# A change to a kernel

A Trainium2 kernel in raw Bass. Each change is traced through the code before it is run; then its result is given, and at the end why.

## The inputs

From the reference program:

~~~python
D_MODEL = 1024
BATCH = 1
SEQ = 512
DEPTH = 1
CHUNK = 64
Q_BLOCK = 128
EPS = 1e-6
SB_HEADS = 8
SB_HEAD_DIM = 64
SB_WIDTH = SB_HEADS * SB_HEAD_DIM
MLA_HEADS = 8
MLA_NOPE_DIM = 64
MLA_ROPE_DIM = 32
MLA_V_DIM = 64
MLA_Q_LORA = 384
MLA_KV_LORA = 256
MLA_QK_DIM = MLA_NOPE_DIM + MLA_ROPE_DIM
MLA_WIDTH = MLA_HEADS * MLA_V_DIM
ROPE_THETA = 10000.0
N_BRANCH = 2
IN_SPLIT_SIZES = (SB_WIDTH, SB_WIDTH, SB_WIDTH, SB_WIDTH,
                  MLA_Q_LORA, MLA_KV_LORA, MLA_ROPE_DIM, MLA_WIDTH,
                  N_BRANCH * D_MODEL)
IN_COLS = sum(IN_SPLIT_SIZES)
DEPTH_2 = 2
N_MIXERS = 2
N_HEADS = 16
HEAD_DIM = D_MODEL // N_HEADS
CONV_WIDTH = 3
D_FF = 4 * D_MODEL
PLE_DIM = 256
N_ATTN = (DEPTH_2 + 1) // 2
N_CONV = DEPTH_2 // 2
RMS_EPS = 1e-6
NEG_INF = -1e30
_drawn_inputs = setup_inputs
def setup_inputs(seed=0):
    out = dict(first_inputs(seed))
    for name, value in second_inputs(seed + 1).items():
        if name != "x":
            out[name + "_2"] = value
    return out
def setup_inputs(seed=0):
    import zlib
    import numpy as np
    out = dict(_drawn_inputs(seed))
    spreads = {}
    factors = {'norm_in_g': 8.0, 'b_gate': 5.283, 'q_norm_g': 8.0, 'kv_norm_g': 8.0, 'norm_f_g': 4.138}
    for name, (base, spread) in spreads.items():
        noise = np.random.default_rng([zlib.crc32(name.encode()), seed]).standard_normal(out[name].shape)
        drawn = base * np.exp(spread * noise) if base else spread * noise
        out[name] = __import__('jax').numpy.asarray(drawn.astype(out[name].dtype))
    for name, factor in factors.items():
        out[name] = (out[name] * factor).astype(out[name].dtype)
    return out
~~~

## The kernel

This version passes the check below. Parts that the changes do not touch are left out, as marked.

~~~python
from contextlib import ExitStack
import concourse.bass as bass
import numpy as np
from concourse import mybir
F32 = mybir.dt.float32
F32R = mybir.dt.float32r
ALU = mybir.AluOpType
ACT = mybir.ActivationFunctionType
AX = mybir.AxisListType.X
P = 128
S = 512
D = 1024
KT = D // P
TT = S // P
HD = 64
SB_HEADS = MLA_HEADS = 8
FOX_HEADS = 16
QK = 96
# ... lines 19 to 26 left out
UNIT = 2048
# ... lines 28 to 38 left out
    cols, width = const_offsets()
# ... lines 40 to 80 left out
        self.first = {}
        self.tile = []
        self.end = []
# ... lines 84 to 100 left out
class Place:
    def __init__(self, tab, name, j, i=0, per=0, passes=1, ahead=0):
        assert per % 2 == 0
        self.tab, self.i, self.per, self.passes = tab, i, per, passes
        self.at = tab.first[name] + j + ahead
        self.slot = self.at % 2
        self.exists = self.at < tab.count
        self.u = self.at + per * i
    @property
    def filler(self):
        return isinstance(self.u, int) and self.tab.filler[self.u]
    @property
    def split_cols(self):
        return slice(UNIT // 2, UNIT) if self.filler else slice(0, UNIT)
    @property
    def raw_cols(self):
        return slice(0, UNIT // 2) if self.filler else slice(0, UNIT)
    def column(self, column, v):
        step = 0
        if self.passes > 1 and self.per:
            step = column[v + self.per] - column[v]
            assert all(column[v + self.per * n] == column[v] + step * n for n in range(self.passes))
        return column[v] + step * self.i
    @property
    def landed(self):
        return self.column(self.tab.landed, self.at)
    @property
    def tile(self):
        return self.column(self.tab.tile, self.at)
    @property
    def bank(self):
        assert self.passes == 1 or not self.per or (self.tab.tile[self.at + self.per] - self.tab.tile[self.at]) % 4 == 0
        return self.tab.tile[self.at] % 4
    @property
    def freed(self):
        if self.at < 2:
            return None
        return self.tab.end[self.at - 2] if self.passes == 1 else self.column(self.tab.tile, self.at - 1)
    @property
    def half_freed(self):
        return self.tab.end[self.at - (4 if self.tab.filler[self.at - 2] else 2)]
# ... lines 142 to 149 left out
def hybrid_block_kernel(nc, ins, out):
    tab = UnitTable()
    ccols, cwidth = const_offsets()
    ctx = ExitStack()
    with ctx:
        def sb(name, shape, dt=F32):
# ... lines 156 to 160 left out
        act_a = sb("act_a", [P, 2, KT, S], F32R)
        act_b = sb("act_b", [P, 2, KT, S], F32R)
# ... lines 163 to 174 left out
        tmp = sb("tmp", [P, 4, S])
# ... lines 176 to 186 left out
        banks = [ctx.enter_context(nc.psum_tensor(f"bank{i}", [P, S], F32)) for i in range(8)]
# ... lines 188 to 197 left out
        def wt(i):
            return work[:, bass.ds(i * S, S)]
# ... lines 200 to 211 left out
        tile_done = sem("tile_done")
        tile_read = sem("tile_read")
# ... lines 214 to 227 left out
        silu_done = sem("silu_done")
        gate_out = sem("gate_out")
# ... lines 230 to 239 left out
        pad_zero = sem("pad_zero")
# ... lines 241 to 246 left out
        rope_spread = sem("rope_spread")
# ... lines 248 to 260 left out
        ATT = {}
        for kind in ("sb", "mla", "fox"):
            ATT[kind] = {n: sem(f"{kind}_{n}") for n in (
# ... lines 264 to 275 left out
        STARTS_FREE = {"sb": ("summed", "out", "gathered"),
                       "mla": ("scores", "out", "gathered"),
                       "fox": ("scores", "out", "gathered")}
        HI_STEPS = {"sb": (3, 5), "mla": (3, 3), "fox": (4, 6)}
        def qk_main(a):
# ... lines 281 to 287 stand in the diff
        PE_LAST = ("z0 z1 z2 t0 z3 t1 z4 t2 z5 t3 z6 g0 t4 v0 z7 g1 t5 t6 g2 t7 v1",
                   "z0 z1 z2 t0 z3 g3 t1 z4 t2 z5 g4 t3 z6 t4 v0 z7 g5 t5 t6 g6 t7 v1")
        ACT_LAST = ("e0 e1 s1 e2 p0 e3 w0 o0 p1 e4 o1 p2 e5 o2 p3 e6 s2 p4 e7 p5 o3 p6 p7",
# ... lines 291 to 297 stand in the diff
        Y_SB, Y_GATE0, Y_GATE1 = 0, 16, 8
        LATENTS = (28, 29, 30, 31, 8)
        BESIDE = {"sb": "gate0", "mla": "gate1", "fox": "fox_qk_next"}
        BESIDE_PASSES = {"mla": MLA_HEADS // 4, "fox": FOX_HEADS // 4 - 1}
# ... lines 302 to 310 left out
        def head_values(kind, i, hh):
            width = (FOX_HEADS if kind == "fox" else SB_HEADS) * HD
            v = work[:, TILES[kind]["v"] * S:TILES[kind]["v"] * S + TT * width].rearrange("p (a n) -> p a n", a=TT)
            return v[:, :, bass.ds(2 * HD * i + hh * HD, HD)]
# ... lines 315 to 322 stand in the diff
        HALVED = {"mlp0": (0, 1), "ple_gate0": (0, 1), "conv_in": (1,), "mlp1": (0, 1), "ple_gate1": (0, 1)}
        POOL_ADDS = range(1, 4)
        NORM_ORDER = "m0 a0 m1 m2 l0 m3 l1 m4 l2 a4 l3 w0 m5 a5 l4 m6 a6 l5 m7 a7 l6 l7 w1"
# ... lines 326 to 330 left out
        def stick_hi(act, A, h, r, offset):
# ... lines 332 to 337 left out
            nc.scalar.activation(act_b[:, 0, kt, valid(kt)], tmp[:, kt, valid(kt)], ACT.Copy).then_inc(A["part_hi"], 1)
        @block.sync
        def _(sp):
            def load(pl, dst, src, first=True):
# ... lines 342 to 344 left out
                sp.dma_start(dst, src).then_inc(raw_landed[pl.slot], 16)
# ... lines 346 to 370 left out
            sp.dma_start(wf_raw[:, :].rearrange("p (k n) -> p k n", k=KT),
                         attn_in[:, :, 3 * D:3 * D + FOX_HEADS]).then_inc(late_landed, 16)
# ... lines 373 to 389 left out
            o_sb = by_k(ins["w_o_sb"][0])
# ... lines 391 to 398 left out
                sp.wait_ge(tile_read, tab.end[tab.first["o_sb"] + 1])
# ... lines 400 to 403 left out
            for j in range(2):
                pl = Place(tab, "q_up", j)
                for h in range(4):
                    src = q_up[:, :, QK * (4 * j + h):QK * (4 * j + h + 1)]
# ... lines 408 to 414 left out
            kv_up = ins["w_kv_up"][0].rearrange("(k p) n -> p k n", p=P)
# ... lines 416 to 419 left out
            o_mla = by_k(ins["w_o_mla"][0])
# ... lines 421 to 441 left out
            def embed_gate(layer):
                gate = by_k(ins["w_ple_gate_2"][layer])
# ... lines 444 to 474 left out
            def conv_source(i, j):
                part, half = j % 3, j // 3
# ... lines 477 to 484 left out
            for a in range(TT):
                for half in range(2) if a == TT - 1 else (slice(None),):
                    cols = half if a < TT - 1 else slice(half * D // 2, (half + 1) * D // 2)
                    sp.wait_ge(out_tile, 2 * a + (2 if a < TT - 1 else half + 1))
                    sp.dma_start(out[0, a * P:(a + 1) * P, cols], token_major(OUT_X)[:, a, cols]).then_inc(out_saved, 16)
            sp.wait_ge(out_saved, 16 * (TT + 1))
        @block.tensor
        def _(pe):
            n = Steps()
            def weights(pl, hl, a, b):
                return wsp[:, pl.slot, hl, a:b]
            def bank(pl, m):
                return banks[(pl.bank + m) % 4]
            def empty(tile, m=0):
                if not isinstance(tile, int) or tile + m >= 4:
                    pe.wait_ge(tile_read, tile + m - 3)
            def three(dst, w, a, first, last, done=None):
                nc.tensor.matmul(dst, w[0], a[0], start=first, stop=False)
                nc.tensor.matmul(dst, w[0], a[1], start=False, stop=False)
                mm = nc.tensor.matmul(dst, w[1], a[0], start=False, stop=last)
                if done is not None:
                    mm.then_inc(done, 1)
            def unit(pl, k_tiles, width, m_tiles, x, ready=None, by_tile=False, start=0, whole=None, first_m=0, late=None):
                pe.wait_ge(w_split, pl.u + 1)
                end = whole or k_tiles
                order = [(k, m) for k in range(start, k_tiles) for m in range(first_m, m_tiles)]
                if by_tile:
                    order.sort(key=lambda km: km[1])
                for k, m in order:
                    if late and (k, m) == order[-2]:
                        late()
                    if ready and m == 0:
                        pe.wait_ge(ready[0], ready[1] + k + 1)
                    if k == 0:
                        empty(pl.tile, m)
                    c = k * width + m * P
                    three(bank(pl, m)[:, :], [weights(pl, hl, c, c + P) for hl in (0, 1)],
                          [x(hl, k) for hl in (0, 1)], k == 0, k == end - 1, tile_done if k == end - 1 else None)
            def first_units(name, ready, j=0):
# ... lines 524 to 526 left out
                for part, (pl, half) in enumerate(((a, 0), (b, 0), (a, 1), (b, 1))):
                    if part in halved:
                        pe.wait_ge(half_split, halves - len(halved) + (1 if pl is b else 2))
                    elif not half or part - 2 in halved:
                        pe.wait_ge(w_split, pl.u + 1)
# ... lines 532 to 540 stand in the diff
                            c = k * 256 + m * P
                            three(bank(pl, m)[:, :], [weights(pl, hl, c, c + P) for hl in (0, 1)],
                                  [from_a(hl, k) for hl in (0, 1)], k == 0, k == KT - 1,
                                  tile_done if k == KT - 1 else None)
            def beside(pl, share, read=None, ready=None):
# ... lines 546 to 548 left out
                if ready:
                    pe.wait_ge(ready, share + 1)
                for m in range(2):
                    c = share * 256 + m * P
# ... lines 553 to 564 stand in the diff
                return act_a[:, hl, k, :]
# ... lines 566 to 572 stand in the diff
                        unit(Place(tab, name, j, i, 2, passes), KT, 256, 2, x, ready if j == 0 else None, by_tile=j == 1)
# ... lines 574 to 577 left out
            def statistics(tiles):
                sum_over_features(tiles, tiles).then_inc(stat_done, 1)
                n.add("stat")
# ... lines 581 to 604 left out
            for r, rows in ((0, 120), (1, 37)):
                nc.tensor.transpose(banks[tile % 4][:, 0:rows], vec_raw[0:rows, r, :], ident[0:rows, 0:rows])\
                    .then_inc(tile_done, 1)
                tile += 1
            pe.wait_ge(x_landed, 16)
            for k in range(KT):
# ... lines 611 to 614 left out
                tr.then_inc(tile_done, 1)
# ... lines 616 to 619 left out
            for j in range(2):
                pl = Place(tab, "sb_v", j)
                unit_tokens(pl, KT, from_a, 256, lambda hl, k: weights(pl, hl, k * 256, (k + 1) * 256))
            for j in range(2):
                unit(Place(tab, "sb_gate", j), KT, 256, 2, from_a)
            A = ATT["sb"]
            pe.wait_ge(pad_zero, 1)
            pe.wait_ge(const_split, CONST_SPLITS)
            with pe.Fori(0, SB_HEADS // 2) as i:
                for hh in range(2):
# ... lines 630 to 636 stand in the diff
                              [qk(hl)[0:HD, c:S] for hl in (0, 1)], True, last, done)
# ... lines 638 to 673 left out
            pe.wait_ge(A["o_ready"], SB_HEADS // 2)
            statistics(3)
            unit(Place(tab, "o_sb", 0), 4, 512, 4, upper_b, by_tile=True)
            statistics(2)
            unit(Place(tab, "o_sb", 1), 4, 512, 4, upper_b, by_tile=True)
            for j in range(2):
                unit(Place(tab, "q_up", j), 3, 512, 4, from_b, (c_ready, 0) if j == 0 else None, by_tile=True)
            pl = Place(tab, "kv_up", 0)
            pe.wait_ge(w_split, pl.u + 1)
# ... lines 683 to 703 stand in the diff
                    dst = banks[s % 3][:, 0:cols]
# ... lines 705 to 729 left out
                def two_pairs(i, orders=(PE_ORDER, PE_ORDER)):
                    for a in range(2):
                        for what, s in steps(orders[a]):
                            if what != "g":
                                {"z": scores, "t": turn, "v": values}[what](2 * i + a, s)
                            elif orders is PE_LAST:
                                beside(Place(tab, "fox_out", 0), s, tab.extra["fox_out"], A["o_ready"])
                            else:
                                beside(Place(tab, BESIDE[kind], a, i, 2, passes), s)
                passes = BESIDE_PASSES[kind]
# ... lines 740 to 750 stand in the diff
            first_units("fox_qk", n["in"])
            n.add("in", KT)
            tile = tab.extra["fox_v"]
            empty(tile)
            for k in range(KT):
# ... lines 756 to 765 stand in the diff
                tile = tab.extra[name]
                pe.wait_ge(p_landed, 16 * (layer + 1))
                for k in range(2):
# ... lines 769 to 771 left out
                        tr = nc.tensor.transpose(banks[tile % 4][:, a * P:(a + 1) * P], work[:, c:c + P], ident)
# ... lines 773 to 779 stand in the diff
                    project_normed(name, x, ready)
# ... lines 781 to 793 left out
            def mlp(layer):
# ... lines 795 to 798 left out
                def chunk(i, first=False, last=False):
                    if first:
                        first_units(name, base)
                    for j in range(2 if first else 0, 8):
# ... lines 803 to 805 left out
                        else:
                            unit(pl, KT, 256, 2, from_b, (hid_ready, hid + KT * i) if j == 4 else None,
                                 by_tile=last and j == 7, late=begin_statistics if last and j == 7 else None)
# ... lines 809 to 875 left out
        def _(act):
            n = Steps()
            def table(name):
                nc.scalar.preload_act_table_set(name)
            def split(pl):
# ... lines 881 to 883 left out
                if pl.freed is not None:
                    act.wait_ge(tile_done, pl.freed)
                nc.scalar.activation(wsp[:, pl.slot, 0, pl.split_cols], raw[:, pl.slot, pl.raw_cols], ACT.Copy)\
                    .then_inc(w_hi, 1)
            def split_half(name, j, half):
                pl = Place(tab, name, j)
                cols = slice(half * UNIT // 2, (half + 1) * UNIT // 2)
                act.wait_ge(raw_landed[pl.slot], pl.landed)
                act.wait_ge(tile_done, pl.freed if half else pl.half_freed)
                nc.scalar.activation(wsp[:, pl.slot, 0, cols], raw[:, pl.slot, cols], ACT.Copy)\
                    .then_inc(w_hi if half else half_hi, 1)
            def ahead(name, j, i=0, per=0, passes=1):
                split(Place(tab, name, j, i, per, passes, ahead=1))
            def square(src, k, parity):
                if not isinstance(k, int) or k >= 2:
                    act.wait_ge(sq_added, n["added"] + k - 1)
                nc.scalar.activation(sq[:, parity, :], src, ACT.Square).then_inc(sq_done, 1)
# ... lines 901 to 903 left out
            def norm_input(gain, order, following=None, meanwhile=None):
                base, x0 = n["in"], n["x"]
                for what, k in steps(order):
                    if what == "h":
                        if order is FIRST_ORDER:
                            act.wait_ge(tile_read, 2 + k + 1)
                        else:
                            act.wait_ge(x_ready, x0 + k + 1)
# ... lines 912 to 931 left out
            def squares_of(name, tiles_at, following=None, split_before=0):
                for j in range(4):
# ... lines 934 to 936 left out
                    for m in range(2):
                        if j == 3 and m == 1 and following:
                            split_half(following, 1, 0)
                        act.wait_ge(tile_read, pl.tile + m + 1)
# ... lines 941 to 950 stand in the diff
            norm_input(G_IN, FIRST_ORDER, following="sb_qk")
            ahead("sb_qk", 1)
            make_rstd(rstd[:, :], D)
            for j in range(2, 4):
# ... lines 955 to 973 stand in the diff
                q, k = (head_rows(kind, which, i, hh) for which in "qk")
                scale = SCALE[kind]
                if moved(kind, hh):
                    at = sum(HI_STEPS[kind]) * i + HI_STEPS[kind][0]
                    act.wait_ge(A["staged"], 3 * (2 * i + 1))
                    nc.scalar.activation(moved_rows("q"), q, ACT.Copy, scale=scale).then_inc(A["stage_hi"], 1)
                    nc.scalar.activation(moved_rows("k"), k, ACT.Copy).then_inc(A["stage_hi"], 1)
                    act.wait_ge(A["stage_hi"], at + 2)
                    q, k, scale = moved_rows("q"), moved_rows("k"), 1.0
                nc.scalar.activation(qk(0)[0:rows, :], q, ACT.Copy, scale=scale).then_inc(A["stage_hi"], 1)
                nc.scalar.activation(qk(2)[0:rows, :], k, ACT.Copy).then_inc(A["stage_hi"], 1)
                if not first:
                    act.wait_ge(A["out"], FREE + 2 * i + hh - 1)
                if kind == "fox":
# ... lines 988 to 995 stand in the diff
                    for r, kt in enumerate(reversed(range(TT))):
# ... lines 997 to 1009 left out
                    for r, kt in enumerate(reversed(range(TT))):
                        act.wait_ge(A["summed"], FREE + 4 * h + r + 1)
                        nc.scalar.activation(tmp[:, kt, valid(kt)], banks[kt][:, valid(kt)], ACT.Exp).then_inc(A["w_exp"], 1)
# ... lines 1013 to 1019 stand in the diff
            def output_hi(kind, k):
                act.wait_ge(ATT[kind]["gathered"], FREE + 2 * k + 2)
                nc.scalar.activation(out_parts(kind, 0, k), output_tile(kind, k), ACT.Copy).then_inc(ATT[kind]["o_hi"], 1)
# ... lines 1023 to 1026 left out
            for k in range(5):
                act.wait_ge(tile_read, latents + k + 1)
# ... lines 1029 to 1034 stand in the diff
                nc.scalar.activation(dst, wt(LATENTS[k]), ACT.Copy).then_inc(c_hi, 1)
            table("sigmoid_and_others")
            for k in range(4):
                nc.scalar.activation(wt(Y_GATE0 + k), wt(Y_GATE0 + k), ACT.Sigmoid, bias=col(G_BGATE + k))\
# ... lines 1039 to 1045 stand in the diff
            for m in range(4):
                nc.scalar.activation(wt(11 + m), wt(TILES["mla"]["gate"] + m), ACT.Sigmoid).then_inc(gate_out, 1)
# ... lines 1048 to 1052 left out
            for j in range(2):
                ahead("q_up", j)
# ... lines 1055 to 1068 stand in the diff
                    j = s % TT
                    act.wait_ge(A["negmax"], 8 * i + s + 1)
                    nc.scalar.activation(tmp[:, s % 4, 0:(j + 1) * P], banks[s % 3][:, 0:(j + 1) * P], ACT.Exp,
                                         bias=negmax[:, s:s + 1], accum_out=rowsum[:, s:s + 1]).then_inc(A["exp"], 1)
                def turned_hi(i, s):
# ... lines 1074 to 1077 left out
                    src = banks[3 + s % 2][:, 0:(j + 1) * P].rearrange("p (b n) -> p b n", b=j + 1)
                    nc.scalar.activation(act_b[:, 0, 0:j + 1, j * P:(j + 1) * P], src, ACT.Copy).then_inc(A["pt_hi"], 1)
                def two_pairs(i, orders=(ACT_ORDER, ACT_ORDER), last=False):
                    for a in range(2):
                        pair = 2 * i + a
                        for what, s in steps(orders[a]):
                            if what == "s":
                                if not (last and a == 1 and s == 2):
                                    stage(kind, pair + s // 2, s % 2)
                            elif what == "w" and orders is ACT_LAST:
                                ahead("fox_out", 0)
                            elif what == "w":
                                ahead(BESIDE[kind], a, i, 2, passes)
                            elif what == "o":
                                output_hi(kind, s)
# ... lines 1093 to 1106 stand in the diff
            for k in range(KT):
                nc.scalar.activation(wt(Y_GATE1 + k), wt(Y_GATE1 + k), ACT.Sigmoid, bias=col(G_BGATE + KT + k))\
                    .then_inc(branch_gate, 1)
            ahead("o_mla", 1)
            for k in range(KT):
                act.wait_ge(gate_merge, k + 1)
                nc.scalar.activation(act_a[:, 0, k, :], wt(Y_SB + k), ACT.Copy).then_inc(merged_hi, 1)
# ... lines 1114 to 1122 left out
            act.wait_ge(forget_log, 1)
# ... lines 1124 to 1130 stand in the diff
                pl = Place(tab, name, 0)
                for m in (m0, m0 + 1):
                    act.wait_ge(tile_done, pl.tile + m + 1)
                    nc.scalar.activation(wt(4 * j + m), banks[(pl.bank + m) % 4][:, :], ACT.Copy).then_inc(tile_read, 1)
# ... lines 1135 to 1262 left out
        def _(dve):
# ... lines 1264 to 1268 left out
            def split(pl):
# ... lines 1270 to 1272 left out
                cols = pl.split_cols
                V.tensor_tensor(wsp[:, pl.slot, 1, cols], raw[:, pl.slot, pl.raw_cols], wsp[:, pl.slot, 0, cols].bitcast(F32),
                                ALU.subtract).then_inc(w_split, 1)
            def split_half(name, j, half):
                pl = Place(tab, name, j)
                cols = slice(half * UNIT // 2, (half + 1) * UNIT // 2)
# ... lines 1279 to 1281 left out
            def ahead(name, j, i=0, per=0, passes=1):
                split(Place(tab, name, j, i, per, passes, ahead=1))
# ... lines 1284 to 1289 left out
            def scaled(dst, pl, m=0):
                V.tensor_tensor(dst, done(pl, m)[:, :], rstd[:, :], ALU.mult).then_inc(tile_read, 1)
# ... lines 1292 to 1334 left out
            def values_out(name, j, at, width, i=0, per=0, passes=1):
                pl = Place(tab, name, j, i, per, passes)
                ahead(name, j, i, per, passes)
                for a in range(TT):
                    c = at * S + a * width + 256 * j
                    V.tensor_scalar(work[:, bass.ds(c + 256 * per * i, 256)], done(pl, a)[:, 0:256],
                                    rstd_tok[:, a:a + 1], None, ALU.mult).then_inc(tile_read, 1)
# ... lines 1342 to 1347 left out
            for mark, (kind, what) in enumerate(marks):
                V.memset(free_mark[:, mark:mark + 1], 0.0).then_inc(ATT[kind][what], FREE)
            tile = tab.extra["sb_qk"]
            for at, width in ((0, 120), (120, 37)):
                dve.wait_ge(tile_done, tile + 1)
                V.tensor_copy(gains[:, at:at + width], banks[tile % 4][:, 0:width]).then_inc(tile_read, 1)
                tile += 1
            for k in range(KT):
                dve.wait_ge(tile_done, tile + 1)
# ... lines 1357 to 1365 left out
            for dst, src in ((identr[:, :], ident), (trir[:, :], rest["tri"]), (negonesr[:, :], rest["negones"]),
                             (maskr[:, 0, :], rest["foxmask"]), (maskr[:, 1, :], rest["mlamask"]),
                             (maskr[:, 2, :], rest["sbmask"])):
                V.tensor_copy(dst, src).then_inc(const_split, 1)
# ... lines 1370 to 1384 left out
            for j in range(2):
                values_out("sb_v", j, TILES["sb"]["v"], SB_HEADS * HD)
# ... lines 1387 to 1402 stand in the diff
                q, k = (head_rows(kind, which, i, hh) for which in "qk")
                scale = SCALE[kind]
                if moved(kind, hh):
                    q, k, scale = moved_rows("q"), moved_rows("k"), None
                dve.wait_ge(A["stage_hi"], end - before_v - 1)
                low(qk(1)[0:rows, :], q, qk(0)[0:rows, :], A["staged"], scale)
                dve.wait_ge(A["stage_hi"], end - before_v)
# ... lines 1410 to 1420 stand in the diff
                rows = slice(hh * HD, (hh + 1) * HD)
                src, dst = banks[4 + hh if kind == "sb" else 5][0:HD, :], output_tile(kind, i)[rows, :]
                if kind == "fox":
                    V.tensor_scalar(dst, src, 1.0, None, ALU.mult).then_inc(A["gathered"], 1)
                else:
                    V.tensor_tensor(dst, src, wt(TILES[kind]["gate"] + i)[rows, :], ALU.mult).then_inc(A["gathered"], 1)
            def output_lo(kind, k):
                dve.wait_ge(ATT[kind]["o_hi"], k + 1)
# ... lines 1429 to 1437 stand in the diff
                    def part_lo(r, offset):
# ... lines 1439 to 1469 left out
                    pl = Place(tab, BESIDE["sb"], hh, i, 2, SB_HEADS // 2)
# ... lines 1471 to 1477 stand in the diff
            for k in range(SB_HEADS // 2):
# ... lines 1479 to 1515 left out
            for j in range(2):
# ... lines 1517 to 1519 left out
                for m in range(4):
                    dst = wt(TILES["mla"]["q"] + 4 * j + m)
                    bank, part = done(pl, m), tmp[64:96, m % 2, :]
                    V.tensor_tensor(dst[0:96, :], bank[0:96, :], rope[0:96, :], ALU.mult).then_inc(dve_step, 1)
                    if 4 * j + m > 1:
                        dve.wait_ge(q_rotated, 4 * j + m - 1)
                    V.tensor_tensor(part, bank[96:128, :], rope[96:128, :], ALU.mult).then_inc(tile_read, 1)
                    dve.wait_ge(dve_step, n.add("step"))
                    dve.wait_ge(tile_read, pl.tile + m + 1)
                    V.tensor_tensor(dst[64:96, :], dst[64:96, :], part, ALU.add).then_inc(q_rotated, 1)
            def softmax_attention(kind, heads):
# ... lines 1531 to 1540 left out
                def turned_lo(i, s):
                    j = s % TT
                    dve.wait_ge(A["pt_hi"], 8 * i + s + 1)
                    src = banks[3 + s % 2][:, 0:(j + 1) * P].rearrange("p (b n) -> p b n", b=j + 1)
# ... lines 1545 to 1550 left out
                def two_pairs(i, orders=(DVE_ORDER, DVE_ORDER), last=False):
                    for a in range(2):
                        pair = 2 * i + a
                        for what, s in steps(orders[a]):
                            if what == "s":
                                if not (last and a == 1 and s == 2):
                                    stage(kind, pair + s // 2, s % 2)
                            elif what == "g":
                                gather(kind, pair, s)
                            elif what == "x":
                                unit_out(i, a, s)
                            elif what == "o":
                                output_lo(kind, s)
# ... lines 1564 to 1579 stand in the diff
                low(act_a[:, 1, k, :], wt(Y_SB + k), act_a[:, 0, k, :], merged)
# ... lines 1581 to 1601 left out
            dve.wait_ge(tile_read, tab.end[tab.first["w_out"] + 3])
# ... lines 1603 to 1617 left out
            tile = tab.extra["fox_v"]
            f, t, total = (tmp[0:FOX_HEADS, a, :] for a in range(3))
            dve.wait_ge(tile_done, tile + 1)
            V.tensor_tensor(f, banks[tile % 4][0:FOX_HEADS, :], rstd[0:FOX_HEADS, :], ALU.mult).then_inc(tile_read, 1)
# ... lines 1622 to 1630 left out
            hi = decay_row[0:FOX_HEADS, 0, :].bitcast(F32)
# ... lines 1632 to 1642 stand in the diff
                for k in range(2):
                    dve.wait_ge(tile_done, tile + k + 1)
# ... lines 1645 to 1649 left out
                for j in range(4):
# ... lines 1651 to 1653 left out
                    for m in range(2):
                        if j == 3 and m == 1:
                            split_half(f"mlp{layer}", 1, 0)
                        if layer == 0 and j == 0:
                            dve.wait_ge(tile_done, pl.tile + m + 1)
                            src = banks[6 + m]
                        else:
                            src = done(pl, m)
                        V.tensor_copy(wt(8 + 2 * j + m), src[:, :]).then_inc(tile_read, 1)
# ... lines 1663 to 1746 left out
            for j in range(12):
# ... lines 1748 to 1753 left out
                part, pair = j % 3, j // 3
# ... lines 1755 to 1887 left out
~~~

## The check

Each version is built for the chip and then run in the instruction-level simulator with its race detector on. The run must end, and the outputs must be finite and agree with the reference within bounds. A version can fail by a data race, a semaphore race, a deadlock, NaN or inf, wrong values, a read of memory that it has not written, or a refusal by the build. The simulator fills memory that was never written with NaN and refuses most reads of bytes that still belong to an earlier tile.

## Change 1, to the kernel above

~~~diff
--- before.py
+++ after.py
@@ -281,7 +281,8 @@
             return head_qk[:, a, :]
         def qk_spare(a):
             return act_b[:, a // 2, 4 + a % 2, :]
-        QK_PARTS = (qk_main, qk_spare)
+        def qk_parts(kind, hh):
+            return (qk_main, qk_spare)[hh ^ (kind == "mla")]
         PE_ORDER = "z0 z1 z2 g0 t0 z3 g1 t1 z4 g2 t2 z5 g3 t3 z6 g4 t4 v0 z7 g5 t5 t6 g6 t7 g7 v1"
         ACT_ORDER = "e0 s1 e1 e2 p0 e3 p1 e4 p2 e5 p3 e6 s2 p4 e7 p5 w0 p6 p7"
         DVE_ORDER = "m0 m1 n0 s1 m2 n1 p0 m3 n2 p1 m4 n3 p2 m5 n4 p3 m6 n5 n6 m7 p4 g0 n7 p5 s2 p6 p7 x0 x1 g1"
@@ -291,7 +292,9 @@
                     "e0 e1 s1 e2 p0 e3 p1 o4 e4 p2 e5 o5 p3 e6 p4 o6 e7 p5 p6 p7")
         DVE_LAST = ("m0 m1 n0 n1 m2 s1 m3 p0 n2 o0 p1 m4 n3 m5 o1 p2 n4 p3 n5 o2 m6 n6 m7 p4 g0 n7 p5 s2 o3 p6 p7 g1",
                     "m0 m1 n0 n1 m2 s1 m3 p0 n2 p1 o4 m4 n3 m5 p2 n4 o5 p3 n5 m6 n6 m7 p4 g0 o6 n7 p5 p6 p7 g1")
-        EARLY_OUT = 7
+        ACT_MLA_LAST = "e0 s1 e1 e2 p0 e3 p1 e4 p2 e5 p3 e6 p4 e7 p5 w0 o0 o1 p6 p7 o2"
+        DVE_MLA_LAST = "m0 m1 n0 s1 m2 n1 p0 m3 n2 p1 m4 n3 p2 m5 n4 p3 m6 n5 n6 m7 p4 g0 n7 p5 o0 p6 o1 p7 x0 x1 o2 g1"
+        EARLY_OUT = {"mla": 3, "fox": 7}
         def steps(order):
             return [(w[0], int(w[1:])) for w in order.split()]
         TILES = {"sb": dict(q=0, k=4, v=8, gate=12), "mla": dict(q=8, k=16, v=28, gate=24), "fox": dict(q=0, k=8, v=16)}
@@ -315,8 +318,9 @@
         decay_parts = ssum[0:48, :]
         def output_tile(kind, i):
             return wt(TILES[kind]["k"] + 2 * i if kind == "mla" else TILES[kind]["q"] + i)
+        UPPER = (6, 7, 4, 5)
         def out_parts(kind, hl, k):
-            return act_a[:, hl, k, :] if kind == "fox" else act_b[:, hl, 4 + k, :]
+            return act_a[:, hl, k, :] if kind == "fox" else act_b[:, hl, UPPER[k], :]
         FIRST_ORDER = "h0 h1 h2 u0 h3 h4 u1 h5 h6 h7 q0 q1 q2 q3 q4 q5 q6 q7"
         FOX_ORDER = "h0 u1 h1 h2 q0 h3 q1 h4 q2 h5 q3 h6 q4 h7 q5 q6 q7"
         HI_ORDER = "h0 h1 e0 h2 h3 w0 q0 q1 h4 w1 h5 q2 q3 h6 q4 h7 q5 q6 q7"
@@ -532,9 +536,9 @@
                     if not half:
                         for m in range(2):
                             empty(pl.tile, m)
-                    if part == 3:
-                        statistics(KT)
                     for k in range(half * KT // 2, (half + 1) * KT // 2):
+                        if part == 3 and k == KT // 2 + 1:
+                            statistics(KT)
                         if pl is a:
                             pe.wait_ge(in_ready, ready + k + 1)
                         for m in range(2):
@@ -553,12 +557,12 @@
                     three(banks[6 + m][:, :], [weights(pl, hl, c, c + P) for hl in (0, 1)],
                           [from_a(hl, share) for hl in (0, 1)], share == 0, share == KT - 1,
                           tile_done if share == KT - 1 else None)
-            def unit_tokens(pl, k_tiles, x, cols, rhs, skip=0):
+            def unit_tokens(pl, k_tiles, x, cols, rhs):
                 pe.wait_ge(w_split, pl.u + 1)
                 for a in range(TT):
-                    empty(pl.tile, skip + a)
+                    empty(pl.tile, a)
                     for k in range(k_tiles):
-                        three(bank(pl, skip + a)[:, 0:cols], [x(hl, k)[:, a * P:(a + 1) * P] for hl in (0, 1)],
+                        three(bank(pl, a)[:, 0:cols], [x(hl, k)[:, a * P:(a + 1) * P] for hl in (0, 1)],
                               [rhs(hl, k) for hl in (0, 1)], k == 0, k == k_tiles - 1,
                               tile_done if k == k_tiles - 1 else None)
             def from_a(hl, k):
@@ -566,7 +570,7 @@
             def from_b(hl, k):
                 return act_b[:, hl, k, :]
             def upper_b(hl, k):
-                return act_b[:, hl, 4 + k, :]
+                return act_b[:, hl, UPPER[k], :]
             def project(name, passes, x, ready=None, first=0):
                 with pe.Fori(first, passes) as i:
                     for j in range(2):
@@ -630,7 +634,7 @@
                     h = 2 * i + hh
                     pl = Place(tab, BESIDE["sb"], hh, i, 2, SB_HEADS // 2)
                     pe.wait_ge(A["staged"], 3 * h + 3)
-                    qk = QK_PARTS[hh]
+                    qk = qk_parts("sb", hh)
                     def scores(kt, last, done=None):
                         c = min(kt * P, S - 2 * P)
                         three(banks[kt][:, c:S], [qk(2 + hl)[0:HD, kt * P:(kt + 1) * P] for hl in (0, 1)],
@@ -683,21 +687,21 @@
             pe.wait_ge(c_ready, 5)
             def kv_latents(hl, k):
                 return head_qk[:, 2 * hl + k, :]
+            def v_cols(hl, k):
+                return weights(pl, hl, k * 1024, (k + 1) * 1024).rearrange("p (h c) -> p h c", h=8)[:, :, HD:P]
+            unit_tokens(pl, 2, kv_latents, S, v_cols)
             for h in range(MLA_HEADS):
-                empty(pl.tile, h)
+                empty(pl.tile, TT + h)
                 for k in range(2):
                     c = k * 1024 + h * P
-                    three(bank(pl, h)[0:HD, :], [weights(pl, hl, c, c + HD) for hl in (0, 1)],
+                    three(bank(pl, TT + h)[0:HD, :], [weights(pl, hl, c, c + HD) for hl in (0, 1)],
                           [kv_latents(hl, k) for hl in (0, 1)], k == 0, k == 1, tile_done if k == 1 else None)
-            def v_cols(hl, k):
-                return weights(pl, hl, k * 1024, (k + 1) * 1024).rearrange("p (h c) -> p h c", h=8)[:, :, HD:P]
-            unit_tokens(pl, 2, kv_latents, S, v_cols, skip=MLA_HEADS)
             def softmax_attention(kind, heads, width):
                 A = ATT[kind]
                 mask = maskr[:, MASK[kind], :]
                 def scores(i, s):
                     hh, j = divmod(s, TT)
-                    qk = QK_PARTS[hh]
+                    qk = qk_parts(kind, hh)
                     if j == 0:
                         pe.wait_ge(A["staged"], 3 * (2 * i + hh) + 3)
                     cols = max((j + 1) * P, 2 * P)
@@ -740,11 +744,11 @@
                 with pe.Fori(0, heads // 4 - 1) as i:
                     two_pairs(i)
                 two_pairs(heads // 4 - 1, *([PE_LAST] if kind == "fox" else []))
+            pe.wait_ge(tile_read, tab.end[tab.first["kv_up"]])
             pe.wait_ge(pad_zero, 2)
             softmax_attention("mla", MLA_HEADS, QK)
-            pe.wait_ge(ATT["mla"]["o_ready"], MLA_HEADS // 2)
             for j in range(2):
-                unit(Place(tab, "o_mla", j), 4, 512, 4, upper_b, by_tile=j == 1)
+                unit(Place(tab, "o_mla", j), 4, 512, 4, upper_b, (ATT["mla"]["o_ready"], 0) if j == 0 else None, by_tile=j == 1)
             project_normed("w_out", from_a, (merged, 0))
             end_statistics()
             n.add("in", KT)
@@ -756,10 +760,10 @@
                 three(banks[tile % 4][0:FOX_HEADS, :], [wf[:, hl, k, :] for hl in (0, 1)],
                       [from_a(hl, k) for hl in (0, 1)], k == 0, k == KT - 1, tile_done if k == KT - 1 else None)
             turn_rstd()
-            with pe.Fori(0, 2) as i:
-                for j in range(2):
-                    pl = Place(tab, "fox_v", j, i, 2, 2)
-                    unit_tokens(pl, KT, from_a, 256, lambda hl, k: weights(pl, hl, k * 256, (k + 1) * 256))
+            for j in range(4):
+                pl = Place(tab, "fox_v", j)
+                unit_tokens(pl, KT, from_a, 256, lambda hl, k: weights(pl, hl, k * 256, (k + 1) * 256))
+            pe.wait_ge(tile_read, tab.end[tab.first["fox_v"] + 3])
             pe.wait_ge(pad_zero, 3)
             softmax_attention("fox", FOX_HEADS, HD)
             def mixer_out(name, layer, x, ready):
@@ -773,7 +777,7 @@
                     tr.then_inc(tile_done, 1)
                     tile += 1
                 if layer == 0:
-                    for share in range(EARLY_OUT, KT):
+                    for share in range(EARLY_OUT["fox"], KT):
                         beside(Place(tab, name, 0), share, ready=ready[0])
                     project_normed(name, x, first=1)
                 else:
@@ -941,10 +945,6 @@
                         k = 2 * j + m
                         square(wt(tiles_at + k), k, (n["squares"] + k) % 2)
                 squared(KT, last=True)
-            def splits(name, passes, per=2):
-                with act.Fori(0, passes) as i:
-                    for j in range(per):
-                        ahead(name, j, i, per, passes)
             table("natural_log_exp_and_others")
             act.wait_ge(prologue_ready, 1)
             act.wait_ge(tile_read, 2)
@@ -955,19 +955,9 @@
                 ahead("sb_qk", j)
             for j in range(2):
                 ahead("sb_v", j)
-            table("sigmoid_and_others")
-            for j in range(2):
-                ahead("sb_gate", j)
-                pl = Place(tab, "sb_gate", j)
-                for m in range(2):
-                    act.wait_ge(tile_read, pl.tile + m + 1)
-                    if j:
-                        act.wait_ge(silu_done, m + 1)
-                    nc.scalar.activation(tmp[:, m, :], wt(TILES["sb"]["gate"] + 2 * j + m), ACT.Sigmoid).then_inc(gate_out, 1)
-            table("natural_log_exp_and_others")
             def stage(kind, i, hh, first=False):
                 A = ATT[kind]
-                qk = QK_PARTS[hh]
+                qk = qk_parts(kind, hh)
                 rows = QK if kind == "mla" else HD
                 if not first:
                     act.wait_ge(A["summed" if kind == "sb" else "scores"], FREE + TT * (2 * i + hh - 1))
@@ -988,8 +978,20 @@
                     pick = consts[0:48, bass.ds(ccols["sel"].start + 2 * i + hh, 1)]
                     nc.scalar.activation(decay_row[:, hh, :], decay_parts, ACT.Copy, scale=pick).then_inc(A["stage_hi"], 1)
                 nc.scalar.activation(head_v[:, hh, 0, :, :], head_values(kind, i, hh), ACT.Copy).then_inc(A["stage_hi"], 1)
+            table("sigmoid_and_others")
+            for j in range(2):
+                ahead("sb_gate", j)
+                if j == 0:
+                    act.wait_ge(tile_read, tab.end[tab.first["sb_v"] + 1])
+                    stage("sb", 0, 0, first=True)
+                pl = Place(tab, "sb_gate", j)
+                for m in range(2):
+                    act.wait_ge(tile_read, pl.tile + m + 1)
+                    if j:
+                        act.wait_ge(silu_done, m + 1)
+                    nc.scalar.activation(tmp[:, m, :], wt(TILES["sb"]["gate"] + 2 * j + m), ACT.Sigmoid).then_inc(gate_out, 1)
+            table("natural_log_exp_and_others")
             A = ATT["sb"]
-            act.wait_ge(tile_read, tab.end[tab.first["sb_v"] + 1])
             def stick_pair(i, last=False):
                 for hh in range(2):
                     h = 2 * i + hh
@@ -1013,7 +1015,6 @@
                         if r:
                             stick_hi(act, A, h, r - 1, TT)
                     stick_hi(act, A, h, TT - 1, TT)
-            stage("sb", 0, 0, first=True)
             with act.Fori(0, SB_HEADS // 2 - 1) as i:
                 stick_pair(i)
             stick_pair(SB_HEADS // 2 - 1, last=True)
@@ -1029,6 +1030,7 @@
                 square(wt(LATENTS[k]), k, (n["squares"] + k) % 2)
             squared(5)
             make_rstd(wt(9), Q_LORA)
+            ahead("o_sb", 0)
             def latent_hi(k):
                 act.wait_ge(c_normed, k + 1)
                 dst = act_b[:, 0, k, :] if k < 3 else head_qk[:, k - 3, :]
@@ -1039,7 +1041,6 @@
                     .then_inc(branch_gate, 1)
             for k in range(3):
                 latent_hi(k)
-            ahead("o_sb", 0)
             for k in range(4, KT):
                 nc.scalar.activation(wt(Y_GATE0 + k), wt(Y_GATE0 + k), ACT.Sigmoid, bias=col(G_BGATE + k))\
                     .then_inc(branch_gate, 1)
@@ -1055,14 +1056,18 @@
             ahead("kv_up", 0)
             pl = Place(tab, "kv_up", 0)
             act.wait_ge(tile_read, pl.tile)
-            for h in range(MLA_HEADS + TT):
-                act.wait_ge(tile_done, pl.tile + h + 1)
-                bank = banks[(pl.bank + h) % 4]
-                if h < MLA_HEADS:
-                    dst, src = wt(TILES["mla"]["k"] + h)[0:HD, :], bank[0:HD, :]
+            for m in range(TT + MLA_HEADS):
+                act.wait_ge(tile_done, pl.tile + m + 1)
+                bank = banks[(pl.bank + m) % 4]
+                if m < TT:
+                    dst, src = wt(TILES["mla"]["v"] + m), bank[:, :]
                 else:
-                    dst, src = wt(TILES["mla"]["v"] + h - MLA_HEADS), bank[:, :]
+                    dst, src = wt(TILES["mla"]["k"] + m - TT)[0:HD, :], bank[0:HD, :]
                 nc.scalar.activation(dst, src, ACT.Copy).then_inc(tile_read, 1)
+                if m == TT + 1:
+                    act.wait_ge(tile_read, pl.tile + TT + 1)
+                    act.wait_ge(rope_spread, 16 * MLA_HEADS)
+                    stage("mla", 0, 0, first=True)
             def softmax_attention(kind, heads):
                 A = ATT[kind]
                 def exponentials(i, s):
@@ -1093,14 +1098,12 @@
                             else:
                                 {"e": exponentials, "p": turned_hi}[what](pair, s)
                 passes = BESIDE_PASSES[kind]
-                stage(kind, 0, 0, first=True)
                 with act.Fori(0, heads // 4 - 1) as i:
                     two_pairs(i)
-                two_pairs(heads // 4 - 1, *([ACT_LAST] if kind == "fox" else []), last=True)
-                for k in range(EARLY_OUT if kind == "fox" else 0, heads // 2):
+                two_pairs(heads // 4 - 1, ACT_LAST if kind == "fox" else (ACT_ORDER, ACT_MLA_LAST), last=True)
+                for k in range(EARLY_OUT[kind], heads // 2):
                     output_hi(kind, k)
             act.wait_ge(tile_read, tab.end[tab.first["kv_up"]])
-            act.wait_ge(rope_spread, 16 * MLA_HEADS)
             softmax_attention("mla", MLA_HEADS)
             ahead("o_mla", 0)
             table("sigmoid_and_others")
@@ -1124,7 +1127,11 @@
             nc.scalar.activation(f, f, ACT.Ln, bias=1.0).then_inc(forget_log, 1)
             act.wait_ge(decay_done, 2)
             nc.scalar.activation(decay_row[0:FOX_HEADS, 0, :], tmp[0:FOX_HEADS, 2, :], ACT.Copy).then_inc(forget_log, 1)
-            splits("fox_v", 2)
+            for j in range(4):
+                ahead("fox_v", j)
+                if j == 2:
+                    act.wait_ge(tile_read, tab.end[tab.first["fox_v"]])
+                    stage("fox", 0, 0, first=True)
             act.wait_ge(tile_read, tab.end[tab.first["fox_v"] + 3])
             softmax_attention("fox", FOX_HEADS)
             def embed_out(name, j, m0):
@@ -1387,16 +1394,9 @@
             def silu(at, sigmoid):
                 dve.wait_ge(gate_out, n.add("gate"))
                 V.tensor_tensor(wt(at), wt(at), sigmoid, ALU.mult).then_inc(silu_done, 1)
-            for j in range(2):
-                pl = Place(tab, "sb_gate", j)
-                ahead("sb_gate", j)
-                for m in range(2):
-                    scaled(wt(TILES["sb"]["gate"] + 2 * j + m), pl, m)
-                for m in range(2):
-                    silu(TILES["sb"]["gate"] + 2 * j + m, tmp[:, m, :])
             def stage(kind, i, hh):
                 A = ATT[kind]
-                qk = QK_PARTS[hh]
+                qk = qk_parts(kind, hh)
                 rows = QK if kind == "mla" else HD
                 end = sum(HI_STEPS[kind]) * i + sum(HI_STEPS[kind][0:hh + 1])
                 before_v = 2 if kind == "fox" else 1
@@ -1410,11 +1410,22 @@
                 low(qk(3)[0:rows, :], k, qk(2)[0:rows, :], A["staged"])
                 dve.wait_ge(A["stage_hi"], end)
                 low(head_v[:, hh, 1, :, :], head_values(kind, i, hh), head_v[:, hh, 0, :, :], A["staged"])
+            def clear_padding():
+                V.memset(act_b[:, 0:2, TT - 1, 2 * P:3 * P].bitcast(F32), 0.0).then_inc(pad_zero, 1)
+            for j in range(2):
+                pl = Place(tab, "sb_gate", j)
+                ahead("sb_gate", j)
+                if j == 0:
+                    clear_padding()
+                    dve.wait_ge(tile_read, tab.end[tab.first["sb_v"] + 1])
+                    stage("sb", 0, 0)
+                for m in range(2):
+                    scaled(wt(TILES["sb"]["gate"] + 2 * j + m), pl, m)
+                for m in range(2):
+                    silu(TILES["sb"]["gate"] + 2 * j + m, tmp[:, m, :])
             def beside_out(dst, pl, m):
                 dve.wait_ge(tile_done, pl.tile + m + 1)
                 V.tensor_tensor(dst, banks[6 + m][:, :], rstd[:, :], ALU.mult).then_inc(tile_read, 1)
-            def clear_padding():
-                V.memset(act_b[:, 0:2, TT - 1, 2 * P:3 * P].bitcast(F32), 0.0).then_inc(pad_zero, 1)
             def gather(kind, i, hh):
                 A = ATT[kind]
                 dve.wait_ge(A["out"], FREE + 2 * i + hh + 1)
@@ -1429,9 +1440,7 @@
                 low(out_parts(kind, 1, k), output_tile(kind, k), out_parts(kind, 0, k), ATT[kind]["o_ready"])
             A = ATT["sb"]
             dve.wait_ge(stash_saved, 16)
-            clear_padding()
             dve.wait_ge(silu_done, 4)
-            dve.wait_ge(tile_read, tab.end[tab.first["sb_v"] + 1])
             def stick_pair(i, last=False):
                 for hh in range(2):
                     h = 2 * i + hh
@@ -1471,7 +1480,6 @@
                     for m in range(2):
                         beside_out(wt(16 + 4 * i + 2 * hh + m), pl, m)
                     gather("sb", i, hh)
-            stage("sb", 0, 0)
             with dve.Fori(0, SB_HEADS // 2 - 1) as i:
                 stick_pair(i)
             stick_pair(SB_HEADS // 2 - 1, last=True)
@@ -1564,16 +1572,17 @@
                             else:
                                 {"m": maxima, "n": normalize, "p": turned_lo}[what](pair, s)
                 passes = BESIDE_PASSES[kind]
-                stage(kind, 0, 0)
                 with dve.Fori(0, heads // 4 - 1) as i:
                     two_pairs(i)
-                two_pairs(heads // 4 - 1, *([DVE_LAST] if kind == "fox" else []), last=True)
-                for k in range(EARLY_OUT if kind == "fox" else 0, heads // 2):
+                two_pairs(heads // 4 - 1, DVE_LAST if kind == "fox" else (DVE_ORDER, DVE_MLA_LAST), last=True)
+                for k in range(EARLY_OUT[kind], heads // 2):
                     output_lo(kind, k)
                 dve.wait_ge(w_split, tab.first[BESIDE[kind]] + 2 * passes + (2 if kind == "fox" else 1))
+            clear_padding()
             dve.wait_ge(rope_spread, 16 * MLA_HEADS)
+            dve.wait_ge(tile_read, Place(tab, "kv_up", 0).tile + TT + 1)
+            stage("mla", 0, 0)
             dve.wait_ge(tile_read, tab.end[tab.first["kv_up"]])
-            clear_padding()
             softmax_attention("mla", MLA_HEADS)
             def merged_lo(k):
                 dve.wait_ge(merged_hi, k + 1)
@@ -1632,11 +1641,13 @@
             V.tensor_copy(decay_parts[0:FOX_HEADS, :], hi).then_inc(dve_step, 1)
             n.add("step")
             chain(V.tensor_tensor(decay_parts[32:32 + FOX_HEADS, :], total, hi, ALU.subtract))
-            with dve.Fori(0, 2) as i:
-                for j in range(2):
-                    values_out("fox_v", j, 16, FOX_HEADS * HD, i, 2, 2)
+            clear_padding()
+            for j in range(4):
+                values_out("fox_v", j, 16, FOX_HEADS * HD)
+                if j == 2:
+                    dve.wait_ge(tile_read, tab.end[tab.first["fox_v"]])
+                    stage("fox", 0, 0)
             dve.wait_ge(tile_read, tab.end[tab.first["fox_v"] + 3])
-            clear_padding()
             softmax_attention("fox", FOX_HEADS)
             def mixer_end(name, layer):
                 tile = tab.extra[name]
~~~

### Trace

1. The hunks, in order.
- `QK_PARTS` becomes `qk_parts(kind, hh)`: mla swaps `head_qk` and act_b slots 4,5.
- New mla-last orders, and `EARLY_OUT = {"mla": 3, "fox": 7}`.
- `UPPER = (6, 7, 4, 5)` in `out_parts` and `upper_b`.
- `first_units`: `statistics(KT)` moves into part 3, at k == 5.
- `unit_tokens` loses `skip`; kv_up computes four v tiles, then eight k tiles.
- PE gains tile_read waits before the mla and fox attention; o_mla waits on `o_ready` per k.
- fox_v is unrolled to four static units on PE, ACT and DVE; `splits` is deleted.
- The first `stage` of sb, mla and fox moves ahead of the end of the preceding projection on ACT and DVE.
- `clear_padding` moves earlier three times; ACT's `ahead("o_sb", 0)` moves earlier.

2. Is the mla parity swap sound? Head 0 now writes `act_b[:, a // 2, 4 + a % 2, :]`, while `kv_latents` reads `head_qk`. PE's earlier reader of slots 4,5 is o_sb through `upper_b`, before q_up and kv_up in PE order. ACT stages only after `tile_done` of kv_up tile 5. q_up reads slots 0..2. Head 1 goes to `head_qk`; ACT and DVE both wait `tile_read >= tab.end[kv_up]` before `softmax_attention`, so the latents have been read. In later heads the wait `FREE + TT * (2 * i + hh - 1)` covers heads up to h-2, the previous user of the same buffer under either parity. Closed.

3. kv_up with tile base T. v: m = 0..3 in all four banks, rhs width 8 × 64 = 512, one bank. k: m = 4..11, rows 0:64. `empty(pl.tile, TT + h)` at h=0 waits tile_read >= T+1, the read of m=0 from that bank. ACT copies in the same order: m < 4 to wt(28+m), then wt(16+m-4). Wt 28..31 held latents, but PE waited `c_ready` 5 before the first kv_up matmul, so the DVE and ACT reads precede. Total 12, as before. Closed.

4. Early mla stage. At m == 5 ACT has issued six copies and waits T+5: four v tiles and head 0's k. Rows 64:96 come from `rope_spread`, waited in full. Could the spread depend on later ACT work? SP's wait `tile_read, tab.end[tab.first["o_sb"] + 1]` is printed before q_up's loads; the spreading lines are left out and are unchanged.
Is q of head 0 complete? ACT waited tile_read >= T, and DVE at q tile 7 waits `q_rotated` >= 6 before its tile_read increment, so wt(8) is finished. DVE waits T+5, then `stage_hi` 1, 2, 3, which ACT gives. PE's kv_up tiles 6..11 need only ACT's reads. tile_read passes from DVE to ACT under ACT's own wait for T, so counts are not mixed. No cycle.

5. Would scores overwrite kv_up banks? `staged` can now reach 3 while ACT still copies k tiles. The new `pe.wait_ge(tile_read, tab.end[tab.first["kv_up"]])` closes that.

6. mla early outputs, last pair 3. ACT o0 and o1 write slots 6,7, which no qk buffer uses. o2 writes slot 4, holding head 6's parts; all its scores s=0..3 were done before e3, which precedes o2 on ACT. o2 waits gathered FREE+6; pair 2's g1 ended the previous DVE order. DVE o0 waits o_hi 1, and ACT reaches o0 after p5 and w0. w0 splits o_mla 0 and waits for the gate1 unit two back, whose PE work belongs to the pair before. The remaining `output(3)` follows g1. No cycle, and o2's DVE half follows the same scores.

7. Can o_mla start too soon on banks 0..3? `o_ready` 1 can precede p6 and p7. PE order places v1 first, which multiplies the turned parts of s=4..7; its waiting lines are left out and unchanged, and it needs those parts written, so banks 3 and 4 have been read. Score banks were read by the exponentials feeding them. `empty` still orders the beside tiles: m=3 waits for both x copies, which do not wait on o_mla. At k=3 PE waits o_ready 4, given after PE's own v1. Slot order 6,7,4,5 matches writer and reader. Closed.

8. First sb stage. ACT does `ahead("sb_gate", 0)`, waits sb_v's end, stages; DVE does its split, clears, waits the same count, then waits stage_hi 1..3. ACT then waits sb_gate reads, which DVE supplies afterwards. The q, k and v reads are covered by the tile_read wait. Head 0 goes to `head_qk`, not tmp, so the sigmoid's tmp use is separate. Copy belongs to every activation set, as the Trainium skill says in ScalarE: Activation LUTs. Closed.

9. `clear_padding` of sb formerly followed `dve.wait_ge(stash_saved, 16)` and now precedes it. Does the stash DMA read act_b slot 3? Its source line is left out. What the retained wait still guards in print is `beside_out(wt(16 + ...))`, DVE writes into work 16..31, consistent with x lying there; sb tiles 0..15 were already written without it. No printed line puts x in act_b. The risk remains unresolved, and no fault is shown.
The mla clear touches slot 3, outside q_up's slots 0..2 and after sb's PE reads. The fox clear runs while the projections use act_a. Both close.

10. fox_v. Columns 256*j for j=0..3 equal the former 512*i + 256*j. Unit 0 holds heads 0..3 of every token tile, so waiting for its end suffices for head 0's v. DVE's decay_parts work precedes its fox_v tile_read increments, so ACT's `pick` copy and overwrite of decay_row follow DVE's reads. ACT has split unit 3 before staging, and DVE's values_out for j=2 precedes its stage; neither needs fox_qk_next. The PE wait for the end of fox_v protects the score banks. Whether an unseen line still calls `splits` cannot be told; its only printed call was replaced.

11. `statistics(KT)` at k=5 is issued once, before unit b's last matmuls; the part-3 waits already passed do not need rstd. It uses a separate sum while open groups continue. Its bank is left out, but it formerly also ran with unit b's groups open. ACT's earlier `ahead("o_sb", 0)` frees on `c_rope`, the unit two back, finished by then; w_hi order is unchanged.

12. No certain fault is found. The riskiest new access is the sb padding clear ahead of `stash_saved`, resting on an unseen source; for the visible risks, mla's early staging is closed by the T+5 wait and PE's kv_up-end wait. The forecast is a pass.

Verdict before the run: it passes the check (chance of passing: 73 in 100).

### Result

The version failed with a data race.

~~~text
PsumBankConflict: PSUM bank conflict (core 0): PE WRITE(bank3) and the earlier DVE READ(bank3) both use PSUM bank 3, partitions 0-31, and nothing orders them: the earlier instruction is DVE instruction #66 and engine PE is only synchronized with DVE instructions through #64.
Prior Instruction I-10714 : DVE TensorTensor wait:S[tile_done]>=28 out=[dt.float32@work_set+6656:[[16384, 128], [1, 512]]] in=[dt.float32@bank3_set:[[512, 128], [1, 512]], dt.float32@rstd_set:[[512, 128], [1, 512]]] op=AluOpType.mult  update:S[tile_read]++1
Current Instruction I-1293 :  PE Matmult wait:S[sb_staged]>=R[PE_tmp_1290] out=[dt.float32@bank3_set+256:[[512, 128], [1, 256]]] in=[dt.float32r@head_qk_set+256:[[2048, 64], [1, 256]], dt.float32r@head_qk_set+1408:[[2048, 64], [1, 128]]] start_tensor_calc=True stop_tensor_calc=False tile_size=(64, 128) tile_position=(0, 0) 
~~~

## Trying a fix

PE's first `sb` score matmul writes bank3, and nothing orders it after DVE instruction #66, which waits for `tile_done` 28 and reads it. That read writes work+6656, tile 13: `sb_gate` unit 0, m=1. PE knows DVE only through #64, the last `low` of `stage("sb", 0, 0)`; #65 and #66 are the two `scaled` reads. The change put this stage before the gate reads, so `staged` 3 no longer implies them. Unit 1's `empty` waits do not cover the last four reads either. The repair must supply the `tile_read` count at `sb_gate`'s end to PE, as mla and fox already have. If the move also lost the order from DVE's last `silu` reads of `tmp` to ACT's attention writes there, that is likely a second race. ACT therefore gets a wait for `silu_done` 4.

~~~diff
--- before.py
+++ after.py
@@ -629,4 +629,5 @@
             A = ATT["sb"]
             pe.wait_ge(pad_zero, 1)
+            pe.wait_ge(tile_read, tab.end[tab.first["sb_gate"] + 1])
             pe.wait_ge(const_split, CONST_SPLITS)
             with pe.Fori(0, SB_HEADS // 2) as i:
@@ -992,4 +993,5 @@
                     nc.scalar.activation(tmp[:, m, :], wt(TILES["sb"]["gate"] + 2 * j + m), ACT.Sigmoid).then_inc(gate_out, 1)
             table("natural_log_exp_and_others")
+            act.wait_ge(silu_done, 4)
             A = ATT["sb"]
             def stick_pair(i, last=False):
~~~

PE's wait covers all four gate reads before any score bank is overwritten, and ACT's wait covers the four `tmp` reads. The gate matmuls precede PE's wait and the four sigmoids precede ACT's, so DVE can reach both counts without a cycle. Left-out lines still carry risk: the source of the stash DMA against the earlier padding clear, and a later fault in the moved mla or fox stages that this stop hid. Chance of passing: 77 in 100.

The patched version passed the check.

The run confirms that the patched version passes; it was not run on a chip. PE's `tile_read` wait cures the bank conflict and keeps the early staging, giving up any overlap of scores with unread gate tiles. ACT's `silu_done` wait is a guess at left-out lines: "likely a second race" is unproven, the printed `tmp` write follows a `summed` wait, and the printed code does not tell whether the wait is needed.

## Why change 1 failed

The rule is that a semaphore orders only what its engine did, or had waited for, before raising it. Before the change DVE's `stage("sb", 0, 0)` followed both gate units in its stream, so PE's `pe.wait_ge(A["staged"], 3 * h + 3)` also implied that every `scaled` read was over. `pad_zero` carried that order too, since `clear_padding()` also followed both gate units, and the change moved it ahead of the `scaled` reads as well. The printed copies that raise `const_split` stand before the gate units in both versions. On a chip the pair would be just as unordered: as the Trainium skill says in PSUM — Partial Sum Buffer, a TensorE write and a VectorE read at once in one bank and quadrant raise `PSUM_COLLISION`. A score written before the read would also replace the gate.

The trace in hindsight. Step 8 went wrong. It checked q, k, v, `head_qk` and tmp, said that "ACT then waits sb_gate reads, which DVE supplies afterwards", and closed without asking which PSUM banks those reads use. The printed PE code goes from `unit(Place(tab, "sb_gate", j), ...)` to waits on `pad_zero`, `const_split` and `staged` only.

Steps 5 and 10 asked exactly this question for mla and fox, where the diff adds a `tile_read` wait on PE; for sb it adds none. Step 9 examined the padding clear's new place ahead of `stash_saved`, and step 12 ranked it riskiest. Step 9 did not ask what PE's `pad_zero` wait had ordered before the move, and step 12's forecast of a pass was wrong. The patched version keeps that order and passes, so the check finds no fault in it.

To carry over. When work that raises a semaphore is moved ahead of reads on the same engine, check that whoever waits on that semaphore and then writes what those reads use is still ordered after them by some other wait, at each of the places where the move is made. For PSUM, check this by bank.
